# Moving the running adaLN modulation sums from the Vector engine to the GpSimd engine, interleaved with the loads that feed them

A Trainium2 kernel in raw Bass, reviewed for correctness before it was run.

## The reference

~~~python
import jax, jax.numpy as jnp
from jax import lax
import numpy as np
D_MODEL = 2048
BATCH = 1
SEQ = 256
DEPTH = 2
GRID_W = 64
CTX_LEN = 256
N_MIXERS = 2
N_HEADS = 16
N_KV_HEADS = 4
HEAD_DIM = D_MODEL // N_HEADS
KV_GROUP = N_HEADS // N_KV_HEADS
KV_DIM = N_KV_HEADS * HEAD_DIM
QKV_DIM = D_MODEL + 2 * KV_DIM
ROPE_THETA = 10000.0
Q_BLOCK = 128
N_FOURIER_GROUPS = 8
FOURIER_GROUP_DIM = D_MODEL // N_FOURIER_GROUPS
D_FF = 4 * D_MODEL
N_MOD = 6
EPS = 1e-6
N_ATTN_LAYERS = (DEPTH + N_MIXERS - 1) // N_MIXERS
N_FOURIER_LAYERS = DEPTH // N_MIXERS
kernel_name = "hybrid_gqa_fourier_dit_block"
def rms_norm(x, g):
    xf = x.astype(jnp.float32)
    y = xf * lax.rsqrt(jnp.mean(xf * xf, axis=-1, keepdims=True) + EPS)
    return (y * g.astype(jnp.float32)).astype(x.dtype)
def modulate(h, shift, scale):
    return h * (1 + scale) + shift
def axial_rope_angles(n_tokens):
    rows = n_tokens // GRID_W
    row = jnp.broadcast_to(jnp.arange(rows)[:, None], (rows, GRID_W)).reshape(-1)
    col = jnp.broadcast_to(jnp.arange(GRID_W)[None, :], (rows, GRID_W)).reshape(-1)
    n_freq = HEAD_DIM // 4
    inv_freq = ROPE_THETA ** (-jnp.arange(n_freq, dtype=jnp.float32) / n_freq)
    ang = jnp.concatenate([row.astype(jnp.float32)[:, None] * inv_freq,
                           col.astype(jnp.float32)[:, None] * inv_freq], axis=-1)
    return jnp.cos(ang), jnp.sin(ang)
def apply_rope(x, cos, sin):
    xp = x.astype(jnp.float32).reshape(x.shape[:-1] + (HEAD_DIM // 2, 2))
    x0, x1 = xp[..., 0], xp[..., 1]
    c = cos[None, :, None, :]
    s = sin[None, :, None, :]
    out = jnp.stack([x0 * c - x1 * s, x0 * s + x1 * c], axis=-1)
    return out.reshape(x.shape).astype(x.dtype)
def project_kv(h, w_kv, k_gain):
    b, n, _ = h.shape
    kv = h @ w_kv
    k, v = jnp.split(kv, 2, axis=-1)
    k = rms_norm(k.reshape(b, n, N_KV_HEADS, HEAD_DIM), k_gain)
    v = v.reshape(b, n, N_KV_HEADS, HEAD_DIM)
    return k, v
def project_qkv(h, w_qkv, q_gain, k_gain):
    b, n, _ = h.shape
    q = rms_norm((h @ w_qkv[:, :D_MODEL]).reshape(b, n, N_HEADS, HEAD_DIM), q_gain)
    k, v = project_kv(h, w_qkv[:, D_MODEL:], k_gain)
    return q, k, v
def latent_attention(q_lat, k_lat, v_lat, k_ctx, v_ctx):
    b, s = q_lat.shape[:2]
    n_blocks = s // Q_BLOCK
    qb = jnp.moveaxis(q_lat.reshape(b, n_blocks, Q_BLOCK, N_KV_HEADS, KV_GROUP, HEAD_DIM), 1, 0)
    scale = HEAD_DIM ** -0.5
    def one_block(q):
        logits = jnp.concatenate([
            jnp.einsum('bqkgd,bskd->bkgqs', q, k_lat),
            jnp.einsum('bqkgd,bskd->bkgqs', q, k_ctx)], axis=-1).astype(jnp.float32) * scale
        p = jax.nn.softmax(logits, axis=-1).astype(v_lat.dtype)
        return (jnp.einsum('bkgqs,bskd->bqkgd', p[..., :s], v_lat)
                + jnp.einsum('bkgqs,bskd->bqkgd', p[..., s:], v_ctx))
    o = lax.map(one_block, qb)
    return jnp.moveaxis(o, 0, 1).reshape(b, s, D_MODEL)
def context_attention(q_ctx, k_ctx, v_ctx):
    b, l = q_ctx.shape[:2]
    q = q_ctx.reshape(b, l, N_KV_HEADS, KV_GROUP, HEAD_DIM)
    logits = jnp.einsum('bqkgd,bskd->bkgqs', q, k_ctx).astype(jnp.float32) * (HEAD_DIM ** -0.5)
    p = jax.nn.softmax(logits, axis=-1).astype(v_ctx.dtype)
    return jnp.einsum('bkgqs,bskd->bqkgd', p, v_ctx).reshape(b, l, D_MODEL)
def fourier_mix(h, w_o):
    b, n, _ = h.shape
    hg = h.astype(jnp.float32).reshape(b, n, N_FOURIER_GROUPS, FOURIER_GROUP_DIM)
    y = jnp.fft.fftn(hg, axes=(1, 3), norm="ortho").real
    return y.reshape(b, n, D_MODEL).astype(h.dtype) @ w_o
def sq_relu_mlp(h, w1, w2):
    return jnp.square(jax.nn.relu(h @ w1)) @ w2
def setup_inputs(seed: int = 0) -> dict:
    key = jax.random.key(seed)
    ks = jax.random.split(key, 16)
    f32 = jnp.float32
    def normal(k, shape, std):
        return jax.random.normal(k, shape, f32) * std
    return {
        "x": normal(ks[0], (BATCH, SEQ, D_MODEL), 1.0),
        "c": normal(ks[1], (BATCH, D_MODEL), 1.0),
        "ctx": normal(ks[2], (BATCH, CTX_LEN, D_MODEL), 1.0),
        "c_ctx": normal(ks[3], (D_MODEL,), 1.0),
        "ada_w": normal(ks[4], (DEPTH, D_MODEL, N_MOD * D_MODEL), 0.02),
        "ada_b": normal(ks[5], (DEPTH, N_MOD * D_MODEL), 0.05),
        "norm_mix_g": 1.0 + normal(ks[6], (DEPTH, D_MODEL), 0.02),
        "norm_mlp_g": 1.0 + normal(ks[7], (DEPTH, D_MODEL), 0.02),
        "attn_w_qkv": normal(ks[8], (N_ATTN_LAYERS, D_MODEL, QKV_DIM), D_MODEL ** -0.5),
        "attn_q_norm_g": 1.0 + normal(ks[9], (N_ATTN_LAYERS, HEAD_DIM), 0.02),
        "attn_k_norm_g": 1.0 + normal(ks[10], (N_ATTN_LAYERS, HEAD_DIM), 0.02),
        "attn_w_o": normal(ks[11], (N_ATTN_LAYERS, D_MODEL, D_MODEL), D_MODEL ** -0.5),
        "fourier_w_o": normal(ks[12], (N_FOURIER_LAYERS, D_MODEL, D_MODEL), D_MODEL ** -0.5),
        "mlp_w1": normal(ks[13], (DEPTH, D_MODEL, D_FF), D_MODEL ** -0.5),
        "mlp_w2": normal(ks[14], (DEPTH, D_FF, D_MODEL), D_FF ** -0.5),
        "final_norm_g": 1.0 + normal(ks[15], (D_MODEL,), 0.02),
    }
def reference(x, c, ctx, c_ctx, ada_w, ada_b, norm_mix_g, norm_mlp_g, attn_w_qkv, attn_q_norm_g,
              attn_k_norm_g, attn_w_o, fourier_w_o, mlp_w1, mlp_w2, final_norm_g):
    cos, sin = axial_rope_angles(x.shape[1])
    silu_c = jax.nn.silu(c)
    silu_cc = jax.nn.silu(c_ctx)
    for i in range(DEPTH):
        mixer = i % N_MIXERS
        j = i // N_MIXERS
        ctx_read_later = any(l % N_MIXERS == 0 for l in range(i + 1, DEPTH))
        mod_lat = (silu_c @ ada_w[i] + ada_b[i])[:, None, :]
        sh1, sc1, g1, sh2, sc2, g2 = jnp.split(mod_lat, N_MOD, axis=-1)
        mod_ctx = silu_cc @ ada_w[i] + ada_b[i]
        csh1, csc1, cg1, csh2, csc2, cg2 = jnp.split(mod_ctx, N_MOD, axis=-1)
        h_lat = modulate(rms_norm(x, norm_mix_g[i]), sh1, sc1)
        if mixer == 0 or ctx_read_later:
            h_ctx = modulate(rms_norm(ctx, norm_mix_g[i]), csh1, csc1)
        if mixer == 0:
            q_l, k_l, v_l = project_qkv(h_lat, attn_w_qkv[j], attn_q_norm_g[j], attn_k_norm_g[j])
            q_l = apply_rope(q_l, cos, sin)
            k_l = apply_rope(k_l, cos, sin)
            if ctx_read_later:
                q_c, k_c, v_c = project_qkv(h_ctx, attn_w_qkv[j], attn_q_norm_g[j], attn_k_norm_g[j])
                o_ctx = context_attention(q_c, k_c, v_c) @ attn_w_o[j]
            else:
                k_c, v_c = project_kv(h_ctx, attn_w_qkv[j][:, D_MODEL:], attn_k_norm_g[j])
            o_lat = latent_attention(q_l, k_l, v_l, k_c, v_c) @ attn_w_o[j]
        else:
            o_lat = fourier_mix(h_lat, fourier_w_o[j])
            if ctx_read_later:
                o_ctx = fourier_mix(h_ctx, fourier_w_o[j])
        x = x + g1 * o_lat
        x = x + g2 * sq_relu_mlp(modulate(rms_norm(x, norm_mlp_g[i]), sh2, sc2), mlp_w1[i], mlp_w2[i])
        if ctx_read_later:
            ctx = ctx + cg1 * o_ctx
            ctx = ctx + cg2 * sq_relu_mlp(modulate(rms_norm(ctx, norm_mlp_g[i]), csh2, csc2),
                                          mlp_w1[i], mlp_w2[i])
    return rms_norm(x, final_norm_g)
_drawn_inputs = setup_inputs
def setup_inputs(seed=0):
    import zlib
    import numpy as np
    out = dict(_drawn_inputs(seed))
    spreads = {}
    factors = {'norm_mix_g': 8.0,
     'norm_mlp_g': 2.786,
     'attn_q_norm_g': 8.0,
     'attn_k_norm_g': 8.0,
     'final_norm_g': 2.774}
    for name, (base, spread) in spreads.items():
        noise = np.random.default_rng([zlib.crc32(name.encode()), seed]).standard_normal(out[name].shape)
        drawn = base * np.exp(spread * noise) if base else spread * noise
        out[name] = __import__('jax').numpy.asarray(drawn.astype(out[name].dtype))
    for name, factor in factors.items():
        out[name] = (out[name] * factor).astype(out[name].dtype)
    return out
~~~

## The kernel before

This version passed the check below.

Parts that the change does not touch are left out, as marked.

~~~python
from contextlib import ExitStack
import numpy as np
import concourse.bass as bass
from concourse import mybir
F32 = mybir.dt.float32
F32R = mybir.dt.float32r
ALU = mybir.AluOpType
ACT = mybir.ActivationFunctionType
AX_X = mybir.AxisListType.X
P = 128
D = 2048
KT = D // P
T = 256
HEADS, KV_HEADS, HD = 16, 4, 128
D_FF = 8192
FT = D_FF // P
GRID_W = 64
EPS = 1e-6
ROOT_D = float(D) ** 0.5
ROOT_HD = float(HD) ** 0.5
SCALE = float(HD) ** -0.5
NC = 1024
RAW = 3
SPLIT = 4
LOOKAHEAD = 4
START = 2 * KT
P_KV = START
P_Q = P_KV + 8
P_WO = (P_Q + 16, P_Q + 160)
P_UP = (P_WO[0] + 16, P_WO[1] + 16)
P_DOWN = (P_UP[0] + 64, P_UP[1] + 64)
N_PIECES = P_DOWN[1] + 64
LAST_SLICE = 2 * N_PIECES
SUMS = [(0, 2), (0, 3), (0, 4), (1, 0), (1, 1), (0, 5), (1, 3), (1, 2), (1, 4), (1, 5)]
ROWS = {0: 0, 5: 1, 7: 2, 9: 3}
COLS = {1: 0, 2: 1, 3: 2, 4: 3, 6: 4, 8: 5}
UP_STEPS = {0: (4, 5, 6), 1: (9,)}
def step_slices(l):
    if l == 0:
        return {(0, 44, 85)[j] + (12 * t) // 5: (v, t) for j, v in enumerate(UP_STEPS[0]) for t in range(KT)}
    return {6 * t: (9, t) for t in range(KT)}
def turns(l):
    return {42: 4, 82: 5, 122: 6} if l == 0 else {106: 9}
V_C, V_CC, V_MIX, V_MLP, V_FIN, V_QG, V_KG = 0, 16, 32, 64, 96, 112, 113
N_MISC = 114
def layer_block(nc, x, c, ctx_in, c_ctx, ada_w, ada_b, norm_mix_g, norm_mlp_g, w_qkv, q_g, k_g, w_o,
# ... lines 47 to 64 left out
    w_lo = sb("w_lo", [P, SPLIT, NC], F32R)
    ada_raw = sb("ada_raw", [P, 2, D])
    base_ada_sum = base[0]
    ada_sum = sb("ada_sum", [P, D])
    g_row = sb("g_row", [P, D])
    ident = sb("ident", [P, P])
    ones = sb("ones", [P, P])
# ... lines 72 to 74 left out
    misc = sb("misc", [P, N_MISC])
    silu = sb("silu", [P, KT, 2])
    sig = sb("sig", [P, 32])
    start_sum = sb("start_sum", [P, 2 * KT, 2])
# ... lines 79 to 112 left out
    junk = place("junk", [P, 2, 512], F32, shared + 4096)
    late_row = place("late_row", [P, D], F32, shared + 8192)
    y_rows = place("y_rows", [P, 2, D], F32, shared + 16384)
    hT = place("hT", [P, 4, 2, T], F32, shared + 36864)
    xn = place("xn", [P, 2, D], F32, shared + 49152)
    ps = stack.enter_context(nc.psum_tensor("ps", [P, 8, 512], F32))
    def sem(name):
        return stack.enter_context(nc.semaphore(name))
    raw_in = [sem(f"raw_in{i}") for i in range(RAW)]
    ada_in = [sem(f"ada_in{i}") for i in range(2)]
    small_in = sem("small_in")
    x_in = sem("x_in")
    ctx_rows_in = sem("ctx_rows_in")
    dft_in_sem = sem("dft_in_sem")
    ones_set = sem("ones_set")
    silu4_zero = sem("silu4_zero")
    silu4_ready = sem("silu4_ready")
    start_out = sem("start_out")
    start_T = sem("start_T")
    col_T = sem("col_T")
    row_T = sem("row_T")
    row_ready = sem("row_ready")
    bias_in = sem("bias_in")
    biased = sem("biased")
    hi_ready = sem("hi_ready")
    lo_ready = sem("lo_ready")
    slice_done = sem("slice_done")
    ada_used = sem("ada_used")
    mod_ready = sem("mod_ready")
    vec_T = sem("vec_T")
    vec_ready = sem("vec_ready")
    sig_ready = sem("sig_ready")
    silu_ready = sem("silu_ready")
    start_mods = sem("start_mods")
    a_ready = sem("a_ready")
    rows_T = sem("rows_T")
    rows_out = sem("rows_out")
    sq_ready = sem("sq_ready")
    sq_used = sem("sq_used")
    rms_ready = sem("rms_ready")
    eps_set = sem("eps_set")
    hrms_ready = sem("hrms_ready")
    t_ready = sem("t_ready")
    mod_done = sem("mod_done")
    hhi_ready = sem("hhi_ready")
    h_ready = sem("h_ready")
    k_out = sem("k_out")
    v_out = sem("v_out")
    q_out = sem("q_out")
    hsq_ready = sem("hsq_ready")
    hss_ready = sem("hss_ready")
    dve_step = sem("dve_step")
    hnorm_ready = sem("hnorm_ready")
    hswap_ready = sem("hswap_ready")
    head_ready = sem("head_ready")
    score_ready = sem("score_ready")
    max_ready = sem("max_ready")
# ... lines 170 to 208 left out
    w2_v = [w2[l].rearrange("(k p) (h n) -> k p h n", p=P, h=2) for l in range(2)]
    ada_v = [ada_w[l].rearrange("(t p) (m n) -> m t p n", p=P, n=D) for l in range(2)]
    block = stack.enter_context(nc.Block())
    @block.sync
    def _(sp):
        def load_piece(piece, src):
            if piece >= RAW:
                sp.wait_ge(lo_ready, 2 * (piece - RAW) + 2)
            sp.dma_start(raw[:, piece % RAW, :, :], src).then_inc(raw_in[piece % RAW], 16)
        for n in range(START):
            load_piece(n, ada_v[0][n // KT, n % KT].rearrange("p (k n) -> p k n", k=2))
        for q in range(8):
            load_piece(P_KV + q, wqkv_v[q, :, :, D:D + NC])
        for b in range(2):
            for q in range(8):
                load_piece(P_Q + 8 * b + q, wqkv_v[q, :, :, b * NC:(b + 1) * NC])
        for l in range(2):
            for k in range(KT):
                load_piece(P_WO[l] + k, wo_v[l][k])
            for b in range(16):
                for q in range(4):
                    sp_dst = raw[:, (P_UP[l] + 4 * b + q) % RAW, :, :].rearrange("p h (k n) -> p (h k) n", k=2)
                    sp.wait_ge(lo_ready, 2 * (P_UP[l] + 4 * b + q - RAW) + 2)
                    sp.dma_start(sp_dst, w1_v[l][b, q]).then_inc(raw_in[(P_UP[l] + 4 * b + q) % RAW], 16)
            for k in range(FT):
                load_piece(P_DOWN[l] + k, w2_v[l][k])
        sp.wait_ge(out_done, 16 * 8)
    @block.gpsimd
    def _(pool):
        def load_ada(n, src):
            if n >= 2:
                pool.wait_ge(ada_used, n - 1)
            pool.dma_start(ada_raw[:, n % 2, :], src).then_inc(ada_in[n % 2], 16)
        nc.gpsimd.memset(tick[:, 0:2], 0.0).then_inc(ticked, 1)
        for i, (lay, m) in enumerate(SUMS):
            for t in range(KT):
                load_ada(16 * i + t, ada_v[lay][m, t])
    @block.scalar
    def _(act):
        def split_hi(s):
            piece = s // 2
            act.wait_ge(raw_in[piece % RAW], 16 * (piece // RAW + 1))
            if s >= SPLIT:
                act.wait_ge(slice_done, s - SPLIT + 1)
            act.activation(w_hi[:, s % SPLIT, :], raw[:, piece % RAW, s % 2, :], ACT.Copy).then_inc(hi_ready, 1)
        def split_block(first, hook=None, pieces=8):
            for p in range(pieces):
                if hook:
                    hook(p)
                for s in (first + 2 * p + LOOKAHEAD, first + 2 * p + 1 + LOOKAHEAD):
                    split_hi(s)
        def square_pair(n, i, src):
            if 8 * n + i >= 2:
                act.wait_ge(sq_used, 8 * n + i - 1)
            act.activation(sq[:, i % 2], src[:, 2 * i:2 * i + 2, :], ACT.Square).then_inc(sq_ready, 1)
        def root(n, bank, slot):
            act.wait_ge(sq_used, 8 * n + 8)
            act.activation(rms[:, slot, :], ps[:, bank, 0:T], ACT.Sqrt, bias=eps_col[:, 0:1]).then_inc(rms_ready, 1)
        act.dma_start(vec_rows[0:96, 0, :], ada_b[0].rearrange("(t p) -> t p", p=P)).then_inc(small_in, 16)
        act.dma_start(vec_rows[0:96, 1, :], ada_b[1].rearrange("(t p) -> t p", p=P)).then_inc(small_in, 16)
        for r, n, v in ((V_C, 16, c[0]), (V_CC, 16, c_ctx), (V_FIN, 16, final_g), (V_QG, 1, q_g[0]), (V_KG, 1, k_g[0])):
            act.dma_start(vec_rows[r:r + n, 2, :], v.rearrange("(t p) -> t p", p=P)).then_inc(small_in, 16)
        act.dma_start(vec_rows[V_MIX:V_MIX + 32, 2, :], norm_mix_g.rearrange("l (t p) -> (l t) p", p=P)).then_inc(small_in, 16)
        act.dma_start(vec_rows[V_MLP:V_MLP + 32, 2, :], norm_mlp_g.rearrange("l (t p) -> (l t) p", p=P)).then_inc(small_in, 16)
        act.dma_start(ident[:, :], ident_in).then_inc(small_in, 16)
        act.dma_start(swap[:, :], swap_in).then_inc(small_in, 16)
        act.dma_start(g_row[0:1, :], ada_b[0:1, 2 * D:3 * D]).then_inc(bias_in, 16)
        act.dma_start(rope[:, :, :], rope_in.rearrange("a p t -> p a t")).then_inc(small_in, 16)
        act.dma_start(x_tm[:, :, :], x[0].rearrange("(a p) d -> p a d", p=P)).then_inc(x_in, 16)
# ... lines 278 to 282 left out
        act.wait_ge(silu4_zero, 1)
        act.activation(silu4[:, :, 0:4:2], silu[:, :, :], ACT.Copy).then_inc(silu4_ready, 1)
        def start_rows_out(m):
            act.wait_ge(slice_done, 32 * (m + 1))
# ... lines 287 to 297 left out
        for s in range(LOOKAHEAD):
            split_hi(s)
        split_block(0, start_hook, pieces=START)
        start_rows_out(1)
        root(0, 2, 0)
# ... lines 303 to 314 left out
        both(0)
        split_block(2 * P_KV, lambda p: both(p + 1) if p < 7 else None)
        act.wait_ge(slice_done, 2 * P_Q)
        for g in range(KV_HEADS):
            act.activation(kT[:, g, :], ps[:, g, :], ACT.Copy).then_inc(k_out, 1)
        def row_out(i, blocks, bank0):
            for b in blocks:
                act.wait_ge(row_T, 4 * ROWS[i] + b + 1)
                act.activation(g_row[:, 512 * b:512 * (b + 1)], ps[:, bank0 + b, :], ACT.Copy).then_inc(row_ready, 1)
        row_out(0, range(4), 4)
        def head_src(r):
# ... lines 326 to 334 left out
        def head_root(r, bank):
# ... lines 336 to 338 left out
            act.activation(hrms[:, :], ps[:, bank, :], ACT.Sqrt, bias=eps_col[:, 1:2]).then_inc(hrms_ready, 1)
        def head_hook(r0, bank):
            return lambda p: head_square(r0 + p // 2) if p % 2 == 0 else head_root(r0 + p // 2, bank)
        split_block(2 * P_Q, head_hook(0, 5))
        for b in range(2):
            act.wait_ge(slice_done, 2 * P_Q + 16 * (b + 1))
            for i in range(4):
                act.activation(qT[:, 8 * b + 2 * i:8 * b + 2 * i + 2, :].rearrange("p a t -> p (a t)"),
                               ps[:, 4 * b + i, :], ACT.Copy).then_inc(q_out, 1)
            if b == 0:
                split_block(2 * P_Q + 16, head_hook(4, 1))
        for n in range(37):
            if n < 32:
# ... lines 352 to 403 left out
        for l in range(2):
# ... lines 405 to 455 left out
            for s in range(128):
# ... lines 457 to 465 left out
                if l == 0 and s == 46:
                    act.dma_start(g_row[0:1, :], ada_b[0:1, 5 * D:6 * D]).then_inc(bias_in, 16)
                if l == 1 and s == 8:
                    act.dma_start(g_row[0:1, :], ada_b[1:2, 5 * D:6 * D]).then_inc(bias_in, 16)
                if s in turns(l) and turns(l)[s] in ROWS:
                    row_out(turns(l)[s], range(4), 4 * ((blk + 1) % 2))
            first = 2 * P_DOWN[l]
# ... lines 473 to 484 left out
            b_half(15)
            split_hi(first + 2)
            relu_square(15)
            split_hi(first + 3)
            for s in range(124):
                if s % 4 == 0 and s // 4 + 3 < 32:
                    if s // 4 + 3 == 30:
                        act.wait_ge(u_ready, 16 * l + 16)
                    u_hi(s // 4 + 3)
                split_hi(first + s + LOOKAHEAD)
                if l == 0 and s == 80:
                    act.wait_ge(ulo_ready, 8)
                    act.dma_start(late_row[0:1, :], ada_b[1:2, 2 * D:3 * D]).then_inc(bias_in, 16)
                if l == 1 and s == 80:
                    act.wait_ge(ulo_ready, 32 + 8)
                    act.dma_start(late_row[:, :], final_g.partition_broadcast(P)).then_inc(fin_in, 16)
            stage_end(2 * l + 1, 2 * P_WO[1] if l == 0 else None)
        for tt in range(2):
            for b in range(4):
                act.wait_ge(fin_out, 4 * tt + b + 1)
                act.dma_start(out[0, tt * P:(tt + 1) * P, 512 * b:512 * (b + 1)],
                              y_rows[:, tt, 512 * b:512 * (b + 1)]).then_inc(out_done, 16)
    @block.vector
    def _(dve):
        def split_lo(s):
            dve.wait_ge(hi_ready, s + 1)
            nc.vector.tensor_tensor(w_lo[:, s % SPLIT, :], raw[:, s // 2 % RAW, s % 2, :],
                                    w_hi[:, s % SPLIT, :].bitcast(F32), ALU.subtract).then_inc(lo_ready, 1)
        def ada_step(v, t):
            n = KT * v + t
            dve.wait_ge(ada_in[n % 2], 16 * (n // 2 + 1))
            if t == 0 and v - 1 in ROWS:
                dve.wait_ge(row_T, 4 * ROWS[v - 1] + 4)
            if n > 0:
                dve.wait_ge(ada_used, n)
            col = silu[:, t, 0:1]
            if t == 0:
                ins = nc.vector.tensor_scalar(ada_sum[:, :], ada_raw[:, n % 2, :], col, None, ALU.mult)
            else:
                ins = nc.vector.scalar_tensor_tensor(ada_sum[:, :], ada_raw[:, n % 2, :], col, ada_sum[:, :],
                                                     ALU.mult, ALU.add)
            ins.then_inc(ada_used, 1)
        def add_bias(v, row):
            dve.wait_ge(ada_used, KT * v + KT)
            dve.wait_ge(bias_in, 16 * (ROWS[v] + 1))
            nc.vector.tensor_tensor(ada_sum[0:1, :], ada_sum[0:1, :], row[0:1, :], ALU.add).then_inc(biased, 1)
        def take_col(v, bank):
            lay, m = SUMS[v]
            col = 96 * lay + 16 * m
            dve.wait_ge(col_T, COLS[v] + 1)
            nc.vector.tensor_tensor(mod_col[:, col:col + 16], ps[:, bank, 0:16], bias_col[:, col:col + 16],
                                    ALU.add).then_inc(mod_ready, 1)
        def gain(n, g0, scale_cols, wait):
            dve.wait_ge(*wait)
            nc.vector.scalar_tensor_tensor(a_col[:, n, :], scale_cols, 1.0, misc[:, g0:g0 + KT], ALU.add,
                                           ALU.mult).then_inc(dve_step, 1)
            steps[0] += 1
            dve.wait_ge(dve_step, steps[0])
            nc.vector.tensor_scalar(a_col[:, n, :], a_col[:, n, :], ROOT_D, None, ALU.mult).then_inc(a_ready, 1)
        def gain_tm(q, g0, col, v):
            dve.wait_ge(mod_ready, COLS[v] + 1)
            nc.vector.scalar_tensor_tensor(a_col[:, q + 2, :], mod_col[:, col:col + 16], 1.0, misc[:, g0:g0 + KT], ALU.add,
                                           ALU.mult).then_inc(a_ready, 1)
        steps = [0]
        lowered = {}
        def step(ins):
            ins.then_inc(dve_step, 1)
            steps[0] += 1
            dve.wait_ge(dve_step, steps[0])
        def invert_rms(n, slot):
            dve.wait_ge(rms_ready, n + 1)
            step(nc.vector.reciprocal(rms[:, slot, :], rms[:, slot, :]))
        def normalise(i, src, slot, r):
            if slot in lowered:
                dve.wait_ge(h_ready, lowered[slot])
            nc.vector.tensor_tensor(tn[:, slot], src[:, 2 * i:2 * i + 2, :],
                                    rms[:, r:r + 1, :].to_broadcast([P, 2, T]), ALU.mult).then_inc(t_ready, 1)
        def lower(c0, i, slot, hi, lo):
            lowered[slot] = c0 + 1
            dve.wait_ge(hhi_ready, c0 + 1)
            nc.vector.tensor_tensor(lo[:, 2 * i:2 * i + 2, :], tn[:, slot],
                                    hi[:, 2 * i:2 * i + 2, :].bitcast(F32), ALU.subtract).then_inc(h_ready, 1)
        def split_block(first, hook=None, ada=None, pieces=8):
            for p in range(pieces):
                if hook:
# ... lines 570 to 578 left out
        nc.vector.memset(eps_col[:, 2:3], EPS).then_inc(eps_set, 1)
        for i, (dst, w) in enumerate(((bias_col[:, 0:96], 96), (bias_col[:, 96:192], 96), (misc[:, :], N_MISC))):
            dve.wait_ge(vec_T, 3)
            nc.vector.tensor_copy(dst, ps[:, 0, i * P:i * P + w]).then_inc(vec_ready, 1)
        dve.wait_ge(sig_ready, 1)
        nc.vector.tensor_tensor(silu[:, :, :], misc[:, 0:32].rearrange("p (a t) -> p t a", a=2),
                                sig[:, :].rearrange("p (a t) -> p t a", a=2), ALU.mult).then_inc(silu_ready, 1)
        dve.wait_ge(silu4_ready, 1)
        nc.vector.tensor_tensor(silu4[:, :, 1:4:2], silu[:, :, :], silu4[:, :, 0:4:2].bitcast(F32),
                                ALU.subtract).then_inc(silu4_ready, 1)
        def start_hook(n):
            if 2 <= n < 18:
                v = n - 2
                dst = (xT if v < 8 else ctxT)[:, 2 * (v % 8):2 * (v % 8) + 2, :]
                dve.wait_ge(rows_T, v + 1)
                nc.vector.tensor_copy(dst, ps[:, v % 2, :].rearrange("p (a t) -> p a t", a=2)).then_inc(rows_out, 1)
        for s in range(LOOKAHEAD):
            split_lo(s)
        split_block(0, start_hook, pieces=START)
        invert_rms(0, 0)
        invert_rms(1, 1)
        dve.wait_ge(start_T, 1)
        step(nc.vector.tensor_reduce(start_sum[:, :, :].rearrange("p f a -> p (f a)"),
                                     ps[:, 0, 0:P].rearrange("p (f h) -> p f h", h=2), AX_X, ALU.add))
        nc.vector.tensor_tensor(mod_col[:, 0:32], start_sum[:, :, 0], bias_col[:, 0:32], ALU.add).then_inc(start_mods, 1)
        nc.vector.tensor_tensor(modc_col[:, :], start_sum[:, :, 1], bias_col[:, 0:32], ALU.add).then_inc(start_mods, 1)
        gain(0, V_MIX, mod_col[:, 16:32], (start_mods, 2))
        gain(1, V_MIX, modc_col[:, 16:32], (start_mods, 2))
        def norm_both(i):
            for n, src in ((0, xT), (1, ctxT)):
                normalise(i, src, n, n)
        def lower_both(i):
            for n, hi, lo in ((0, h_hi, h_lo), (1, hc_hi, hc_lo)):
                lower(2 * i + n, i, n, hi, lo)
        norm_both(0)
        lower_both(0)
        def kv_hook(p):
            if p < 7:
                norm_both(p + 1)
                lower_both(p + 1)
        def kv_ada(p):
            for t in (2 * p, 2 * p + 1):
                ada_step(0, t)
        split_block(2 * P_KV, kv_hook, kv_ada)
        dve.wait_ge(slice_done, 2 * P_Q)
        for st in range(4):
            nc.vector.tensor_copy(vS[:, st, :], ps[:, 4 + st, :]).then_inc(v_out, 1)
        add_bias(0, g_row)
        step(nc.vector.tensor_scalar(misc[:, V_QG:V_KG + 1], misc[:, V_QG:V_KG + 1], ROOT_HD, None, ALU.mult))
        def head_src(r):
            return kT[:, r, :] if r < 4 else qT[:, 2 * (r - 4):2 * (r - 4) + 2, :].rearrange("p a t -> p (a t)")
        def head_norm(r):
            dve.wait_ge(hrms_ready, r + 1)
            step(nc.vector.reciprocal(hrms[:, :], hrms[:, :]))
            g = V_KG if r < 4 else V_QG
            nc.vector.scalar_tensor_tensor(head_src(r), head_src(r), misc[:, g:g + 1], hrms[:, :], ALU.mult,
                                           ALU.mult).then_inc(hnorm_ready, 1)
        def head_rope(r, bank):
            heads = 1 if r < 4 else 2
            dve.wait_ge(hswap_ready, r + 1)
            dst = head_src(r)[:, 0:heads * T].rearrange("p (a t) -> p a t", a=heads)
            sw = ps[:, bank, 0:heads * T].rearrange("p (a t) -> p a t", a=heads)
            rot = hrot[:, 0:heads * T].rearrange("p (a t) -> p a t", a=heads)
            cos = rope[:, 0:1, :].to_broadcast([P, heads, T])
            sin = rope[:, 1:2, :].to_broadcast([P, heads, T])
            if r:
                dve.wait_ge(head_ready, r)
            step(nc.vector.tensor_tensor(rot, sw, sin, ALU.mult))
            step(nc.vector.tensor_tensor(dst, dst, cos, ALU.mult))
            nc.vector.tensor_tensor(dst, dst, rot, ALU.add).then_inc(head_ready, 1)
        def head_hook(r0, bank):
            def hook(p):
                if p % 2 == 1:
                    if p > 1:
                        head_rope(r0 + p // 2 - 1, bank + 1)
                    head_norm(r0 + p // 2)
            return hook
        for b in range(2):
            split_block(2 * P_Q + 16 * b, head_hook(4 * b, 5 if b == 0 else 1),
                        lambda p: ada_step(1, 8 * b + p))
            head_rope(4 * b + 3, 6 if b == 0 else 2)
        take_col(1, 0)
        for n in range(37):
            if n < 32 and n % 2 == 0:
                ada_step(2, n // 2)
            if n < 32:
                dve.wait_ge(score_ready, n + 1)
                step(nc.vector.tensor_reduce(nmax[:, n, 0:1], ps[:, n % 3, :], AX_X, ALU.max))
                nc.vector.tensor_scalar(nmax[:, n, 1:2], nmax[:, n, 0:1], -SCALE, None, ALU.mult).then_inc(max_ready, 1)
            m = n - 1
            if 0 <= m < 32:
                dve.wait_ge(exp_ready, m + 1)
                step(nc.vector.reciprocal(nmax[:, m, 3:4], nmax[:, m, 2:3]))
                nc.vector.tensor_scalar(prob[:, m % 3, :], prob[:, m % 3, :], nmax[:, m, 3:4], None,
                                        ALU.mult).then_inc(prob_ready, 1)
            if n % 3 == 2 and n <= 11:
                head_norm(8 + n // 3)
            if n % 3 == 1 and 4 <= n <= 13:
                head_rope(8 + n // 3 - 1, 7)
            if n >= 5 and n % 2 == 1:
                h = (n - 5) // 2
                dve.wait_ge(o_hi_ready, h + 1)
                nc.vector.tensor_tensor(h_lo[:, h, :], ps[:, 5 + h % 2, 0:T], h_hi[:, h, :].bitcast(F32),
                                        ALU.subtract).then_inc(o_ready, 1)
        take_col(2, 0)
        def gate_bank(q, j):
            tt, nb = j // 4, j % 4
            cols = slice(512 * nb, 512 * (nb + 1))
            if j < 7:
                dve.wait_ge(bank_full, 7 * q + j + 1)
            else:
                dve.wait_ge(slice_done, 2 * P_WO[q // 2] + 32 if q % 2 == 0 else 2 * P_DOWN[q // 2] + 128)
            if j == 0:
                dve.wait_ge(row_ready, 4 * q + 4)
            nc.vector.tensor_tensor(gated[:, j % 2, :], ps[:, 4 * (1 - tt) + nb, :], g_row[:, cols], ALU.mult).then_inc(gated_ready, 1)
            dve.wait_ge(gated_ready, 8 * q + j + 1)
            nc.vector.tensor_tensor(x_tm[:, tt, cols], x_tm[:, tt, cols], gated[:, j % 2, :], ALU.add).then_inc(x_blk, 1)
        def total(q, tt):
            dve.wait_ge(sq_done, 8 * q + 4 * tt + 4)
            nc.vector.tensor_reduce(rstd[:, tt, 0:1], ss[:, 4 * tt:4 * tt + 4], AX_X, ALU.add).then_inc(ss_ready, 1)
        def invert(q, tt):
            dve.wait_ge(root_ready, 2 * q + tt + 1)
            step(nc.vector.reciprocal(rstd[:, tt, 1:2], rstd[:, tt, 1:2]))
        def normed(q, tt, b):
            cols = slice(512 * b, 512 * (b + 1))
            nc.vector.tensor_scalar(xn[:, tt, cols], x_tm[:, tt, cols], rstd[:, tt, 1:2], None, ALU.mult).then_inc(xn_ready, 1)
        def h_split(q, i):
            c0 = 8 * q + i
# ... lines 707 to 709 left out
            nc.vector.tensor_tensor(h_lo[:, 2 * i:2 * i + 2, :], hT[:, i % 4], h_hi[:, 2 * i:2 * i + 2, :].bitcast(F32),
                                    ALU.subtract).then_inc(hl_ready, 1)
        def stage_end(q, next_first, middle=None):
            for j in range(5):
                gate_bank(q, j)
# ... lines 715 to 730 left out
                    normed(q, 1, b)
        for l in range(2):
            if l == 1:
                split_lo(2 * P_WO[1] + 1)
                dve.wait_ge(dft_hi_ready, 1)
                nc.vector.tensor_tensor(dft_lo[:, :, :], dft[:, :, :], dft_hi[:, :, :].bitcast(F32),
                                        ALU.subtract).then_inc(dft_ready, 1)
                h_split(1, 0)
                h_split(1, 1)
                for g in range(9):
                    if g < 8:
                        for nt in range(2):
                            dve.wait_ge(zhi_ready, 2 * g + nt + 1)
                            nc.vector.tensor_tensor(z_lo[:, g % 2, nt, :], ps[:, 2 * (g % 2) + nt, :],
                                                    z_hi[:, g % 2, nt, :].bitcast(F32), ALU.subtract).then_inc(z_ready, 1)
                    if g + 2 < 8:
                        h_split(1, g + 2)
                    if g >= 1:
                        dve.wait_ge(yhi_ready, g)
                        nc.vector.scalar_tensor_tensor(h_lo[:, 2 * g - 2:2 * g, :],
                                                       ps[:, 4 + (g - 1) % 2, :].rearrange("p (a t) -> p a t", a=2), 1.0 / T,
                                                       h_hi[:, 2 * g - 2:2 * g, :].bitcast(F32),
                                                       ALU.mult, ALU.subtract).then_inc(y_ready, 1)
                split_lo(2 * P_WO[1] + 2)
                split_lo(2 * P_WO[1] + 3)
            first = 2 * P_WO[l]
            v = 3 if l == 0 else 8
            for s in range(28):
                if s % 2 == 0:
                    ada_step(v, s // 2)
                split_lo(first + s + LOOKAHEAD)
            ada_step(v, 14)
            ada_step(v, 15)
            q = 2 * l
            def scales():
                take_col(v, 7)
                if l == 0:
                    gain_tm(0, V_MLP, 64, 2)
                else:
                    gain_tm(2, V_MLP + KT, 160, 8)
            stage_end(q, 2 * P_UP[l], scales)
            first = 2 * P_UP[l]
            split_lo(first + 1)
            h_split(q, 0)
            split_lo(first + 2)
            h_split(q, 1)
            split_lo(first + 3)
            h_split(q, 2)
            def add_halves(blk):
                bank0 = 4 * (blk % 2)
                rows = u[:, 4 * blk:4 * blk + 4, :]
                dve.wait_ge(b_out, 16 * l + blk + 1)
                nc.vector.tensor_tensor(rows, ps[:, bank0:bank0 + 4, 0:T], rows, ALU.add).then_inc(ab_ready, 1)
            sums = step_slices(l)
            for s in range(128):
                blk, p = s // 8, s % 8
                if blk == 0 and p < 5:
                    h_split(q, p + 3)
                if blk and p == 0:
                    add_halves(blk - 1)
                if s < 124:
                    split_lo(first + s + LOOKAHEAD)
                if s in sums:
                    ada_step(*sums[s])
                    if sums[s][0] in ROWS and sums[s][1] == KT - 1:
                        add_bias(sums[s][0], g_row)
                if s in turns(l) and turns(l)[s] in COLS:
                    take_col(turns(l)[s], 4 * ((blk + 1) % 2))
                    if turns(l)[s] == 4:
                        gain_tm(1, V_MIX + KT, 112, 4)
            first = 2 * P_DOWN[l]
            def u_lo(i):
                slot = 2 * (i % 8)
                dve.wait_ge(uhi_ready, 32 * l + i + 1)
                nc.vector.tensor_tensor(h_lo[:, slot:slot + 2, :], u[:, 2 * i:2 * i + 2, :],
                                        h_hi[:, slot:slot + 2, :].bitcast(F32), ALU.subtract).then_inc(ulo_ready, 1)
            for i in range(3):
                u_lo(i)
            split_lo(first)
            split_lo(first + 1)
            add_halves(15)
            split_lo(first + 2)
            split_lo(first + 3)
            for s in range(124):
                if s % 4 == 0 and s // 4 + 3 < 32:
                    u_lo(s // 4 + 3)
                split_lo(first + s + LOOKAHEAD)
                if l == 0 and s % 7 == 2 and s // 7 < KT:
                    ada_step(7, s // 7)
                    if s // 7 == KT - 1:
                        add_bias(7, late_row)
            stage_end(2 * l + 1, 2 * P_WO[1] if l == 0 else None)
        dve.wait_ge(fin_in, 16)
        for tt in range(2):
            for b in range(4):
                cols = slice(512 * b, 512 * (b + 1))
                nc.vector.scalar_tensor_tensor(y_rows[:, tt, cols], x_tm[:, tt, cols], rstd[:, tt, 1:2], late_row[:, cols],
                                               ALU.mult, ALU.mult).then_inc(fin_out, 1)
    @block.tensor
    def _(pe):
        mm = nc.tensor.matmul
        def three(dst, w_h, w_l, m_h, m_l, start, stop):
            mm(dst, w_h, m_h, start=start, stop=False, skip_group_check=True)
            mm(dst, w_h, m_l, start=False, stop=False, skip_group_check=True)
            return mm(dst, w_l, m_h, start=False, stop=stop, skip_group_check=True)
        def tile_out(bank0, j):
            return ps[:, bank0 + j // 2, (j % 2) * T:(j % 2 + 1) * T]
        def project_slice(s, bank0, rows, first, last):
            pe.wait_ge(lo_ready, s + 1)
            for j in range(8):
                w = slice(j * P, (j + 1) * P)
                ins = three(tile_out(bank0, j), w_hi[:, s % SPLIT, w], w_lo[:, s % SPLIT, w], h_hi[:, rows, :],
                            h_lo[:, rows, :], first and j % 2 == 0, last)
            ins.then_inc(slice_done, 1)
        def turn_col(v, bank):
            pe.wait_ge(ada_used, KT * (v + 1))
            for f in range(KT):
                ins = mm(ps[:, bank, f:f + 1], ada_sum[:, f * P:(f + 1) * P], ones[:, 0:1], start=True, stop=True)
            ins.then_inc(col_T, 1)
        def turn_row(v, blocks, bank0):
            pe.wait_ge(biased, ROWS[v] + 1)
            for b in blocks:
                mm(ps[:, bank0 + b, :], ones[:, :], ada_sum[:, 512 * b:512 * (b + 1)], start=True, stop=True).then_inc(row_T, 1)
        def bank_of(tt, nb):
            return ps[:, 4 * (1 - tt) + nb, :]
# ... lines 856 to 869 left out
        def rows_last(first, k0):
# ... lines 871 to 877 left out
            ins.then_inc(slice_done, 1)
        def turn_x(q, tt, i, bank, wait_bank=None):
            pe.wait_ge(xn_ready, 8 * min(q, 2) + 4 * tt + i // 2 + 1)
            for k in range(2):
# ... lines 882 to 903 left out
        pe.wait_ge(small_in, 16 * 12)
        for i, n in enumerate((96, 96, N_MISC)):
            nc.tensor.transpose(ps[:, 0, i * P:i * P + n], vec_rows[0:n, i, :], ident[0:n, 0:n]).then_inc(vec_T, 1)
        def turn_rows(v):
# ... lines 908 to 920 left out
            ins.then_inc(rows_T, 1)
        pe.wait_ge(silu4_ready, 2)
        pe.wait_ge(ones_set, 1)
        for n in range(START):
# ... lines 925 to 943 left out
        for s in range(16):
            if s % 2 == 0:
                pe.wait_ge(h_ready, s + 2)
            pe.wait_ge(lo_ready, 2 * P_KV + s + 1)
            for j in range(4):
                w = slice(j * P, (j + 1) * P)
                for st, (sh, sl) in enumerate(((h_hi, h_lo), (hc_hi, hc_lo))):
                    three(ps[:, j, st * T:(st + 1) * T], w_hi[:, s % SPLIT, w], w_lo[:, s % SPLIT, w], sh[:, s, :], sl[:, s, :],
                          s == 0 and st == 0, s == 15)
# ... lines 953 to 973 left out
        for b in range(2):
            for s in range(16):
# ... lines 976 to 985 left out
                if s % 4 == 0 and s:
                    head_swap(4 * b + s // 4 - 1, 6 if b == 0 else 2)
                project_slice(2 * P_Q + 16 * b + s, 4 * b, s, s == 0, s == 15)
            head_swap(4 * b + 3, 6 if b == 0 else 2)
        pe.wait_ge(head_ready, 8)
# ... lines 991 to 1026 left out
        for l in range(2):
            q = 2 * l
            if l == 1:
# ... lines 1030 to 1039 left out
                def stage2(g):
                    pe.wait_ge(z_ready, 2 * g + 2)
                    if g == 0:
                        pe.wait_ge(row_ready, 4 * ROWS[7] + 2)
                    if g >= 2:
                        pe.wait_ge(y_ready, g - 1)
# ... lines 1046 to 1078 left out
            else:
                pe.wait_ge(z_ready, 16)
                pe.wait_ge(y_ready, 8)
                pe.wait_ge(row_ready, 4 * ROWS[7] + 4)
            for k in range(KT - 2):
                for half in range(2):
# ... lines 1085 to 1094 left out
            for i in range(3):
                turn_pair(i)
            pe.wait_ge(mod_ready, COLS[v] + 1)
            turn_pair(3)
            pe.wait_ge(x_blk, 8 * q + 8)
            for blk in range(16):
# ... lines 1101 to 1104 left out
                for p in range(8):
# ... lines 1106 to 1110 left out
                    t = turns(l).get(8 * blk + p)
                    if t is not None:
                        pe.wait_ge(ab_ready, 16 * l + blk)
                        if t in ROWS:
                            turn_row(t, range(4), 4 * ((blk + 1) % 2))
                            pe.wait_ge(row_ready, 4 * ROWS[t] + 4)
                        else:
                            turn_col(t, 4 * ((blk + 1) % 2))
                            pe.wait_ge(mod_ready, COLS[t] + 1)
            first = 2 * P_DOWN[l]
            for k in range(FT - 2):
# ... lines 1122 to 1130 left out
def constants():
# ... lines 1132 to 1138 left out
    tok = np.arange(T)
    row, col = (tok // GRID_W).astype(np.float32), (tok % GRID_W).astype(np.float32)
    ang = np.concatenate([row[:, None] * inv, col[:, None] * inv], axis=1)
    ang = np.repeat(ang.T, 2, axis=0).astype(np.float64)
    rope = np.stack([np.cos(ang), np.sin(ang)]).astype(np.float32)
# ... lines 1144 to 1147 left out
_INS = ["x", "c", "ctx", "c_ctx", "ada_w", "ada_b", "norm_mix_g", "norm_mlp_g", "attn_w_qkv", "attn_q_norm_g",
        "attn_k_norm_g", "attn_w_o", "fourier_w_o", "mlp_w1", "mlp_w2", "final_norm_g"]
def kernel(**inputs):
# ... lines 1151 to 1156 left out
    for name in _INS:
        a = _np.ascontiguousarray(inputs[name])
        arrays[f"in_{name}"] = a
        args.append(nc.dram_tensor(f"in_{name}", a.shape, _mybir.dt.from_np(a.dtype), kind="ExternalInput").ap())
    for name, a in zip(("ident", "swap", "rope", "dft"), constants()):
        arrays[f"const_{name}"] = a
        args.append(nc.dram_tensor(f"const_{name}", a.shape, _mybir.dt.from_np(a.dtype), kind="ExternalInput").ap())
    args.append(nc.dram_tensor("out_0", (1, T, D), _mybir.dt.float32, kind="ExternalOutput").ap())
# ... lines 1165 to 1168 left out
~~~

## The change

The ten adaLN modulation vectors computed outside the matmul path are sums over 16 row tiles of `ada_w`, each tile weighted by a column of `silu`. The change takes this work off the Vector engine, which also makes the low halves of every weight slice, and gives it to GpSimd, which already issues the `ada_raw` loads. GpSimd issues load n, then does step n-1 as an in-place scale followed by an add into `ada_sum`, with `ada_scaled` between the two. The Vector engine keeps the bias additions, which wait on `ada_used`, and the column reads, which wait on `col_T`, so the sums can run ahead of the main pipeline.

~~~diff
--- before.py
+++ after.py
@@ -137,8 +137,9 @@
     hi_ready = sem("hi_ready")
     lo_ready = sem("lo_ready")
     slice_done = sem("slice_done")
     ada_used = sem("ada_used")
+    ada_scaled = sem("ada_scaled")
     mod_ready = sem("mod_ready")
     vec_T = sem("vec_T")
     vec_ready = sem("vec_ready")
     sig_ready = sem("sig_ready")
@@ -239,11 +240,33 @@
             if n >= 2:
                 pool.wait_ge(ada_used, n - 1)
             pool.dma_start(ada_raw[:, n % 2, :], src).then_inc(ada_in[n % 2], 16)
         nc.gpsimd.memset(tick[:, 0:2], 0.0).then_inc(ticked, 1)
-        for i, (lay, m) in enumerate(SUMS):
-            for t in range(KT):
-                load_ada(16 * i + t, ada_v[lay][m, t])
+        def ada_step(v, t):
+            n = KT * v + t
+            pool.wait_ge(ada_in[n % 2], 16 * (n // 2 + 1))
+            if t == 0 and v - 1 in ROWS:
+                pool.wait_ge(row_T, 4 * ROWS[v - 1] + 4)
+            if t == 0 and v - 1 in COLS:
+                pool.wait_ge(col_T, COLS[v - 1] + 1)
+            if n > 0:
+                pool.wait_ge(ada_used, n)
+            else:
+                pool.wait_ge(silu4_ready, 2)
+            col = silu[:, t, 0:1]
+            if t == 0:
+                ins = nc.gpsimd.tensor_scalar(ada_sum[:, :], ada_raw[:, n % 2, :], col, None, ALU.mult)
+            else:
+                nc.gpsimd.tensor_scalar(ada_raw[:, n % 2, :], ada_raw[:, n % 2, :], col, None, ALU.mult).then_inc(ada_scaled, 1)
+                pool.wait_ge(ada_scaled, n - n // KT)
+                ins = nc.gpsimd.tensor_tensor(ada_sum[:, :], ada_raw[:, n % 2, :], ada_sum[:, :], ALU.add)
+            ins.then_inc(ada_used, 1)
+        order = [(lay, m, t) for lay, m in SUMS for t in range(KT)]
+        for n, (lay, m, t) in enumerate(order):
+            load_ada(n, ada_v[lay][m, t])
+            if n >= 1:
+                ada_step((n - 1) // KT, (n - 1) % KT)
+        ada_step(9, KT - 1)
     @block.scalar
     def _(act):
         def split_hi(s):
             piece = s // 2
@@ -509,22 +532,8 @@
         def split_lo(s):
             dve.wait_ge(hi_ready, s + 1)
             nc.vector.tensor_tensor(w_lo[:, s % SPLIT, :], raw[:, s // 2 % RAW, s % 2, :],
                                     w_hi[:, s % SPLIT, :].bitcast(F32), ALU.subtract).then_inc(lo_ready, 1)
-        def ada_step(v, t):
-            n = KT * v + t
-            dve.wait_ge(ada_in[n % 2], 16 * (n // 2 + 1))
-            if t == 0 and v - 1 in ROWS:
-                dve.wait_ge(row_T, 4 * ROWS[v - 1] + 4)
-            if n > 0:
-                dve.wait_ge(ada_used, n)
-            col = silu[:, t, 0:1]
-            if t == 0:
-                ins = nc.vector.tensor_scalar(ada_sum[:, :], ada_raw[:, n % 2, :], col, None, ALU.mult)
-            else:
-                ins = nc.vector.scalar_tensor_tensor(ada_sum[:, :], ada_raw[:, n % 2, :], col, ada_sum[:, :],
-                                                     ALU.mult, ALU.add)
-            ins.then_inc(ada_used, 1)
         def add_bias(v, row):
             dve.wait_ge(ada_used, KT * v + KT)
             dve.wait_ge(bias_in, 16 * (ROWS[v] + 1))
             nc.vector.tensor_tensor(ada_sum[0:1, :], ada_sum[0:1, :], row[0:1, :], ALU.add).then_inc(biased, 1)
@@ -615,12 +624,9 @@
         def kv_hook(p):
             if p < 7:
                 norm_both(p + 1)
                 lower_both(p + 1)
-        def kv_ada(p):
-            for t in (2 * p, 2 * p + 1):
-                ada_step(0, t)
-        split_block(2 * P_KV, kv_hook, kv_ada)
+        split_block(2 * P_KV, kv_hook)
         dve.wait_ge(slice_done, 2 * P_Q)
         for st in range(4):
             nc.vector.tensor_copy(vS[:, st, :], ps[:, 4 + st, :]).then_inc(v_out, 1)
         add_bias(0, g_row)
@@ -653,15 +659,12 @@
                         head_rope(r0 + p // 2 - 1, bank + 1)
                     head_norm(r0 + p // 2)
             return hook
         for b in range(2):
-            split_block(2 * P_Q + 16 * b, head_hook(4 * b, 5 if b == 0 else 1),
-                        lambda p: ada_step(1, 8 * b + p))
+            split_block(2 * P_Q + 16 * b, head_hook(4 * b, 5 if b == 0 else 1))
             head_rope(4 * b + 3, 6 if b == 0 else 2)
         take_col(1, 0)
         for n in range(37):
-            if n < 32 and n % 2 == 0:
-                ada_step(2, n // 2)
             if n < 32:
                 dve.wait_ge(score_ready, n + 1)
                 step(nc.vector.tensor_reduce(nmax[:, n, 0:1], ps[:, n % 3, :], AX_X, ALU.max))
                 nc.vector.tensor_scalar(nmax[:, n, 1:2], nmax[:, n, 0:1], -SCALE, None, ALU.mult).then_inc(max_ready, 1)
@@ -755,13 +758,9 @@
                 split_lo(2 * P_WO[1] + 3)
             first = 2 * P_WO[l]
             v = 3 if l == 0 else 8
             for s in range(28):
-                if s % 2 == 0:
-                    ada_step(v, s // 2)
                 split_lo(first + s + LOOKAHEAD)
-            ada_step(v, 14)
-            ada_step(v, 15)
             q = 2 * l
             def scales():
                 take_col(v, 7)
                 if l == 0:
@@ -789,12 +788,10 @@
                 if blk and p == 0:
                     add_halves(blk - 1)
                 if s < 124:
                     split_lo(first + s + LOOKAHEAD)
-                if s in sums:
-                    ada_step(*sums[s])
-                    if sums[s][0] in ROWS and sums[s][1] == KT - 1:
-                        add_bias(sums[s][0], g_row)
+                if s in sums and sums[s][0] in ROWS and sums[s][1] == KT - 1:
+                    add_bias(sums[s][0], g_row)
                 if s in turns(l) and turns(l)[s] in COLS:
                     take_col(turns(l)[s], 4 * ((blk + 1) % 2))
                     if turns(l)[s] == 4:
                         gain_tm(1, V_MIX + KT, 112, 4)
@@ -814,12 +811,10 @@
             for s in range(124):
                 if s % 4 == 0 and s // 4 + 3 < 32:
                     u_lo(s // 4 + 3)
                 split_lo(first + s + LOOKAHEAD)
-                if l == 0 and s % 7 == 2 and s // 7 < KT:
-                    ada_step(7, s // 7)
-                    if s // 7 == KT - 1:
-                        add_bias(7, late_row)
+                if l == 0 and s == 7 * KT:
+                    add_bias(7, late_row)
             stage_end(2 * l + 1, 2 * P_WO[1] if l == 0 else None)
         dve.wait_ge(fin_in, 16)
         for tt in range(2):
             for b in range(4):
~~~

## The check

The check is the build for the chip, then a run in the instruction-level simulator with its race detector on. The run must end, and the outputs must be finite and agree with the reference within bounds. The ways it can end:

A. it passes
B. a data race: two accesses to the same memory (SBUF, PSUM or DRAM) that nothing orders, a PSUM bank conflict among them
C. a semaphore race: a wait that different increments can meet, or an increment or clear that is not ordered with a wait and can change what the wait sees
D. deadlock or hang: instructions wait on each other for ever, whether the build finds the cycle, the simulator stops, or the run times out
E. NaN or inf turns up in an output or on the way
F. wrong values: finite, but they differ from the reference by more than the check allows
G. a read of memory that was never written or still holds another tile's data, or an access out of bounds
H. the build refuses the kernel: no space, an operand or instruction that the hardware rules do not allow, or a check of the builder such as low-precision accumulation
I. the chip stops the program with an error

## The review, before the run

**Counts.** Step n waits `ada_scaled >= n - n // KT`. With n = 16v + t, there have been 15v + t scales by then, so the wait is exact. `ada_used` rises once per step, to 160, and now only Pool raises it. `add_bias` and `turn_col` wait for 16v + 16. Pool cannot pass that value until the vector has been turned, so the count still names one state.

**`ada_raw`.** Load n waits `ada_used >= n - 1`, so step n-2, the last user of slot n % 2, has finished. Step n waits `16 * (n // 2 + 1)` on its parity's semaphore, and two loads on one semaphore never overlap. The in-place scale is ordered before the add by `ada_scaled`. The Trainium skill's GPSIMD Engine Reference says consecutive Pool instructions are not a barrier between the Q7 cores; the explicit waits cover that. Safe.

**`ada_sum` between vectors.** After a row vector, step (v, 0) waits `row_T` at `4 * ROWS[v - 1] + 4`, which comes after `biased` and so after the Vector write to row 0. After a column vector it waits the new `col_T` at `COLS[v - 1] + 1`. Both cover every PE read. Safe.

**Deadlock.** Pool's step for v needs only the PE turn of v-1, which is earlier in PE order. `add_bias(5)` still falls at s = 44 + 36 = 80, before the turn at 82. `add_bias(9)` falls at s = 90, before 106. `add_bias(7)` moves to s = 112, inside `range(124)`. No cycle found.

**`silu`.** Step 0 waits `silu4_ready >= 2`. The second increment comes from the Vector subtract that follows the `silu` write. Safe as a read-after-write.

**Build.** GpSimd takes a `[P, 1]` scalar pointer and SBUF operands only, with no PSUM. One more semaphore is no problem. The arithmetic splits a fused multiply and add into two instructions, which is harmless within fp32.

**Least trusted: the bytes of `ada_sum` before step 0.** `base_ada_sum = base[0]` stands directly above `ada_sum = sb("ada_sum", [P, D])`. The address is useful only for `place(...)`, so some other buffer very likely shares these 8 KiB. That placement is in lines not shown.

The previous `ada_step(0, 0)` sat in the Vector stream at `split_block(2 * P_KV, kv_hook, kv_ada)`. That is after `dve.wait_ge(start_T, 1)` and after the whole start phase, so a start-only buffer could safely lie there. The new step 0 has only `ada_in` and `pool.wait_ge(silu4_ready, 2)`. It can run while PE is at n = 0 of `START` = 32 pieces.

The natural tenants are live during exactly that time. `silu4` has a `silu4_zero` step although columns 0 to 3 are all written, so it is probably zero-padded. At `[P, KT, P]` it would be 16 × 128 × 4 = 8192 bytes, exactly the size of `ada_sum`. PE reads it as an operand through all 32 start pieces, and `silu4_ready >= 2` is the very moment those reads begin. `sq` (read by PE until `sq_used`) and the start rows (read until `start_T`) would be equally exposed. Only `vec_rows`, which is finished before `silu`, would be covered.

SBUF is nearly full, which supports sharing. `raw` 24, `w_hi` and `w_lo` 32, `ada_raw` 16, `ada_sum` and `g_row` 16 already make 88 KiB. `x_tm`, `h_hi`/`h_lo` and a 64 KiB shared area bring it to about 200 KiB.

A tenant in the Fourier phase would be exposed too. Step (8, 0) used to wait for the `P_WO[1]` loop and now needs only `row_T >= 12`. A tenant after layer 1's up projection would be safe.

No shown line orders Pool's first write after the start phase. The race detector should report that before any value is compared.

Chances: A 20%, B 68%, C 2%, D 3%, E 1%, F 2%, G 1%, H 3%, I 0%.

Forecast: B

## The result

The version read memory that it had not written, or went out of bounds.

~~~text
RuntimeError: Attempt to read data for sbuf tensor silu4_78 (id: 35) accessed memory that's potentially conflicting with
  - ada_sum_56 (line 51, 
~~~

## The repair

A later version passed the same check. Against the failing version:

~~~diff
--- before.py
+++ after.py
@@ -245,19 +245,19 @@
             n = KT * v + t
             pool.wait_ge(ada_in[n % 2], 16 * (n // 2 + 1))
             if t == 0 and v - 1 in ROWS:
                 pool.wait_ge(row_T, 4 * ROWS[v - 1] + 4)
             if t == 0 and v - 1 in COLS:
                 pool.wait_ge(col_T, COLS[v - 1] + 1)
             if n > 0:
                 pool.wait_ge(ada_used, n)
             else:
-                pool.wait_ge(silu4_ready, 2)
+                pool.wait_ge(slice_done, 2 * START)
             col = silu[:, t, 0:1]
             if t == 0:
                 ins = nc.gpsimd.tensor_scalar(ada_sum[:, :], ada_raw[:, n % 2, :], col, None, ALU.mult)
             else:
                 nc.gpsimd.tensor_scalar(ada_raw[:, n % 2, :], ada_raw[:, n % 2, :], col, None, ALU.mult).then_inc(ada_scaled, 1)
                 pool.wait_ge(ada_scaled, n - n // KT)
                 ins = nc.gpsimd.tensor_tensor(ada_sum[:, :], ada_raw[:, n % 2, :], ada_sum[:, :], ALU.add)
             ins.then_inc(ada_used, 1)
         order = [(lay, m, t) for lay, m in SUMS for t in range(KT)]
~~~

## Why

The message names the pair. A read through `silu4` touched bytes that conflict with `ada_sum`, so the two tensors share SBUF. The placement is not printed, but `base_ada_sum = base[0]`, just above `ada_sum = sb("ada_sum", [P, D])`, saves the address at which another buffer can be put.

Here, where `silu4` is filled first, sharing is legal only if the last read of `silu4` comes before the first write of `ada_sum`. That first write is step 0, the `t == 0` branch for `v = 0`: `tensor_scalar(ada_sum[:, :], ...)`.

Before the change this order came from the position of step 0 in the Vector stream. `ada_step(0, 0)` ran inside `split_block(2 * P_KV, kv_hook, kv_ada)`. That is after `split_block(0, start_hook, pieces=START)` and after `dve.wait_ge(start_T, 1)`, so the start phase was over. No wait inside `ada_step` said this.

The change moves the step to GpSimd, whose stream holds nothing from the start phase. Step 0 is left with two waits: `ada_in[0]` for its load, and `pool.wait_ge(silu4_ready, 2)`. The second count is raised by the Vector subtract that writes `silu4[:, :, 1:4:2]`. It marks `silu4` as filled, not as finished with.

PE waits for the same count, `pe.wait_ge(silu4_ready, 2)`, and only then enters `for n in range(START)`. With `START = 2 * KT = 32` pieces of two slices each, 64 slices lie ahead. So one value lets PE begin its start phase and lets Pool overwrite the shared bytes.

The order of events is this:
- The Vector subtract brings `silu4_ready` to 2.
- Pool, with its load landed, writes `ada_sum`.
- A later read through `silu4` finds bytes now belonging to `ada_sum`, and the simulator refuses it.

Among the printed instructions, the Vector subtract also reads `silu4`, but it finishes before the count reaches 2 and cannot be the refused read. The ScalarE copy only writes it. That leaves, most likely, the start matmuls on PE, whose bodies are left out.

The repair changes one line: `pool.wait_ge(slice_done, 2 * START)` replaces the `silu4_ready` wait. `slice_done` rises once per slice, so 64 means that the last start slice has completed; `start_rows_out(1)` waits for the same number, `32 * (m + 1)` with `m = 1`. The Trainium skill's TensorE page says matmuls complete in program order, so every earlier start matmul is done too.

The wait still protects the read of `silu`. PE passed `silu4_ready >= 2` before its first start slice, and that count follows the write of `silu`.

It adds no cycle. Loads 0 and 1 are issued before step 0 without a wait, and the start slices take their weights through `raw`, which SP fills. Step 0 is the only place that needs the wait, because every later step follows it in Pool's stream and waits for `ada_used`.

This is a cure: it puts the missing order between the last use of one tenant and the first write of the next, and the version passed with the race detector on. The other printed lines of that hunk are unchanged context. The in-place scale, `ada_scaled` and the new `col_T` wait stayed as they were in the passing version, so they are not part of the fault.

The cut-off message does not show which instruction made the refused read, how far the two tensors overlap, or whether the race detector would have spoken had the read been allowed.

## On a chip

It would do harm: the Trainium skill's architecture page says the engines run in parallel and that unsynchronised access to the same memory is a real hazard, and here Pool would overwrite an operand that PE still reads, which would make the start modulations wrong. By the code at most `RAW = 3` of the 32 start pieces can have been loaded when `silu4_ready` reaches 2, so most of the start phase lies ahead and the overwrite would very likely land inside it (not run on a chip).

## The review in hindsight

The review named the cause but chose another letter. It pointed at `ada_sum` before step 0, named `silu4` first among the likely tenants, and saw that `silu4_ready >= 2` "is the very moment those reads begin". What decided this was comparing the Vector position of the old step 0 with the two waits left in the new one.

The step that went wrong is "The race detector should report that before any value is compared." It took missing order to mean a race report, and gave G 1%. The two accesses go through different tensors over the same bytes, and here the simulator refused a read of bytes that belong to another tensor. With `silu4` as the tenant, the code makes such a read likely: Pool's write needs only the first load and a count already reached, while PE's first start matmul also waits for `lo_ready`, and `split_lo(0)` comes after the subtract that raises that count in the Vector stream. A read through `silu4` therefore comes after a write through `ada_sum`, which is a refused read, reported as G.

The suspicion about a tenant in the Fourier phase did not come true: the repaired version passed with that part unchanged.

## What to carry to other kernels

When work moves to another engine, list what its old place in the instruction stream ordered, and give the new place a wait for each item; buffers sharing an address are easy to miss. The first write to a shared address must be ordered after the last access of the previous tenant, reads included; a semaphore saying that tenant has been filled gives no such order. Where the two tenants are different tensors, a read through the old name that comes after the new tenant's write can be refused by the simulator before any race is reported.
